# A change to a kernel

A Trainium2 kernel in raw Bass for eight cores. Each change is traced through the code before it is run; then its result is given, and at the end why.

## The inputs

From the reference program:

~~~python
D_MODEL = 1024
BATCH = 4
SEQ = 4096
DEPTH = 1
CHUNK = 64
LEFT_CHUNKS = 8
BAND = (LEFT_CHUNKS + 1) * CHUNK
D_MIX = D_MODEL
D_ATTN = D_MIX // 2
HEAD_DIM = 64
N_HEADS = D_ATTN // HEAD_DIM
D_CONV = D_MIX - D_ATTN
CONV_GROUPS = 8
CONV_WIDTH = 31
MAX_REL = 128
D_FF = 2816
D_IN = 3 * D_ATTN + 2 * D_CONV
EPS = 1e-6
NEG_INF = -1e30
kernel_name = "hymba_conformer_chunk_attn_conv_block"
def setup_inputs(seed: int = 0) -> dict:
    key = jax.random.key(seed)
    ks = jax.random.split(key, 20)
    L = DEPTH
    f32 = jnp.float32
    def normal(k, shape, scale):
        return jax.random.normal(k, shape, f32) * scale
    def gain(k, shape):
        return 1.0 + 0.02 * jax.random.normal(k, shape, f32)
    return {
        "x": jax.random.normal(ks[0], (BATCH, SEQ, D_MODEL), f32),
        "ffn1_norm": gain(ks[1], (L, D_MODEL)),
        "ffn1_gate": normal(ks[2], (L, D_MODEL, D_FF), D_MODEL ** -0.5),
        "ffn1_up": normal(ks[3], (L, D_MODEL, D_FF), D_MODEL ** -0.5),
        "ffn1_down": normal(ks[4], (L, D_FF, D_MODEL), D_FF ** -0.5),
        "mix_norm": gain(ks[5], (L, D_MODEL)),
        "w_in": normal(ks[6], (L, D_MODEL, D_IN), D_MODEL ** -0.5),
        "rel_bias": normal(ks[7], (L, 2 * MAX_REL + 1, N_HEADS), 0.1),
        "dw_kernel": normal(ks[8], (L, CONV_WIDTH, D_CONV), CONV_WIDTH ** -0.5),
        "dw_bias": normal(ks[9], (L, D_CONV), 0.02),
        "conv_ln_g": gain(ks[10], (L, D_CONV)),
        "conv_ln_b": normal(ks[11], (L, D_CONV), 0.02),
        "w_out": normal(ks[12], (L, D_MIX, D_MODEL), D_MIX ** -0.5),
        "ffn2_norm": gain(ks[13], (L, D_MODEL)),
        "ffn2_gate": normal(ks[14], (L, D_MODEL, D_FF), D_MODEL ** -0.5),
        "ffn2_up": normal(ks[15], (L, D_MODEL, D_FF), D_MODEL ** -0.5),
        "ffn2_down": normal(ks[16], (L, D_FF, D_MODEL), D_FF ** -0.5),
        "final_norm": gain(ks[17], (D_MODEL,)),
    }
~~~

## The kernel

This version passes the check below. Parts that the changes do not touch are left out, as marked.

~~~python
import numpy as np
from collections import namedtuple
from contextlib import ExitStack
import concourse.bass as bass
import concourse.mybir as mybir
from concourse.bass_utils import run_bass_kernel_spmd
F32 = mybir.dt.float32
BF16 = mybir.dt.bfloat16
AF = mybir.ActivationFunctionType
ALU = mybir.AluOpType
D = 1024
DFF = 2816
EPS = 1e-6
HALF = [(0, 12), (12, 10)]
CS_GAIN = 0
CS_DWB = 32
CS_LNG = 64
CS_LNB = 96
CS_RB = 128
CS_N = 136
CC_U = 5
CC_S = 0
CC_I = 80 * CC_U
CC_O = CC_I + 128
CC_N = CC_O + 128
C2_N = 80 * (16 - CC_U)
FB = [[[(1, 2, 0), (1, 2, 0)], [(3, 4), (3, 4)]], [[(0, 1, 2), (1, 2)], [(3, 4), (3, 4)]]]
COLS = [[(384, 512), (0, 512), (0, 512), (0, 512), (0, 512)], [(0, 512), (0, 512), (0, 512), (0, 512), (0, 384)]]
OWN = [(1, 2), (3, 4)]
XS = [0, 1, 2, 0, 1]
HS = [0, 1, 2, 0, 2]
KS = [0, 1, 2, 0, 1]
CSTEPS = [(144, 128), (128, 112)]
CFRONT = [(16, 0), (0, 0)]
HIST = 4
TABLES = 4
RAW = [(1, 2), (0, 1, 2)]
CONVS = [[3,3],[2,3]]
AFFINE = [[(3,),(3,)],[(3,),(3,)]]
ENDS = [((0, 256), (256, 512)), ((0, 256), (256, 384))]
STEPS = [
    ([(-1, 0, 512, 0)], (0, 128, 256), (448,)),
    ([(0, 0, 512, 0)], (0, 256, 128), ()),
    ([(-4, 0, 128, 0), (-2, 0, 384, 128)], None, (64, 448)),
    ([(-3, 0, 256, 0), (2, 256, 512, 256)], (256, 512, 128), (192,)),
    ([(3, 384, 512, 0), (1, 128, 512, 128)], (0, 384, 0), ()),
]
STEPS_FRONT = [
    ([(-1, 0, 512, 0)], (0, 128, 256), (448,)),
    ([(0, 0, 512, 0)], (0, 256, 128), ()),
    ([(1, 128, 512, 128)], (128, 384, 128), ()),
    ([(2, 256, 512, 256)], (256, 512, 128), ()),
    ([(3, 384, 512, 0)], (0, 128, 128), ()),
]
STEPS_SHORT = [
    ([(-1, 0, 384, 0)], (0, 128, 256), ()),
    ([(0, 0, 384, 0)], (0, 256, 128), ()),
    ([(-4, 0, 128, 0), (-2, 0, 384, 128)], None, (64, 448)),
    ([(-3, 0, 256, 0), (2, 256, 384, 256)], (256, 384, 128), (192,)),
    ([(1, 128, 384, 128)], (128, 384, 128), ()),
]
def steps_of(part, b):
    if part == 0 and b == 1:
        return STEPS_FRONT
    if part == 1 and b == 4:
        return STEPS_SHORT
    return STEPS
def step_columns(pieces):
    return min(c for _, _, _, c in pieces), max(c + q1 - q0 for _, q0, q1, c in pieces)
def width(part, b):
    return COLS[part][b][1] - COLS[part][b][0]
def blk(b):
    return (b - 1) % 2
ADDED = {(0, 0, 3): 7, (0, 0, 4): 4, (0, 2, 2): 4, (0, 2, 4): 4, (0, 1, 1): 6, (0, 1, 3): 6, (0, 3, 1): 6, (0, 3, 3): 6,
         (1, 0, 2): 4, (1, 0, 3): 7, (1, 0, 4): 4, (1, 2, 2): 4, (1, 2, 4): 4, (1, 1, 1): 6, (1, 1, 3): 6, (1, 3, 1): 6,
         (1, 3, 3): 6}
LAG = 2
EARLY = [[4,4],[4,6]]
AHEAD = [[7, 7], [4, 4]]
SHARE = [[[3, 2, 2, 2], [3, 2, 2, 2]], [[3, 3, 3, 3], [2, 2, 1, 1]]]
SPOTS = [4, 4, 1, 3, 0, 2]
def attention_plan(front, bs, ahead, fill):
    out = []
    steps = [(0, 0, 0)] * front + [(b, j, s) for b in bs for j in range(4) for s in range(5)]
    last = [s == (4 if b > 0 else 0) for b, j, s in steps]
    nq = 0
    def scores(upto):
        nonlocal nq
        while nq < min(upto, len(steps)):
            out.append(("qk",) + steps[nq])
            nq += 1
    scores(2)
    out += ahead
    late = None
    for e in range(len(steps) + LAG + 5):
        k = e - LAG
        if e < len(steps):
            out.append(("ex",) + steps[e])
            out.append(("em",) + steps[e])
        if late is not None and e == late[2] + 2:
            out.append(("nl",) + late[:2])
        if late is not None and e == late[2] + 3:
            out += [("nx",) + late[:2], ("at",) + late[:2]]
            late = None
        if 0 <= k < len(steps) and last[k]:
            out.append(("pv",) + steps[k])
            late = steps[k][:2] + (e,)
            out.append(("oc",) + late[:2])
            scores(e + 3)
            out += fill[k]
        elif 0 <= k < len(steps):
            scores(e + 3)
            out.append(("pv",) + steps[k])
            out += fill[k]
        else:
            scores(e + 3)
    return out
def added(part, w, b):
    return ADDED.get((part, w, b), 0)
def make_plan(part):
    P = []
    fa, fb, fc = FB[part][0][0]
    def gu(f, b, pc, f2):
        if part == 0 and b == 0 and f2 == 1:
            return
        P.append(("gu", f, b, pc, f2))
        taken(f, b, pc, f2)
    def taken(f, b, pc, f2):
        if f == 0 and b in RAW[part]:
            P.extend([("gx", f, b, pc, f2), ("gs", f, b, pc, f2), ("gy", f, b, pc, f2), ("gm", f, b, pc, f2)])
        else:
            P.extend([("gs", f, b, pc, f2), ("gm", f, b, pc, f2)])
    def sq(w, b, *kcs):
        for k in kcs:
            P.append(("sq", w, b, k))
            if 0 < k < added(part, w, b):
                P.append(("sa", w, b, k))
    def st(w, b, *kcs):
        P.extend(("st", w, b, k) for k in kcs if k >= added(part, w, b) - 1)
    def rs(w, b):
        P.append(("rs", w, b))
    def ap(w, b, *kcs):
        P.extend(("ap", w, b, k) for k in kcs)
    def ffn(sb, f):
        bs = FB[part][sb][f]
        if sb == 0 and f == 0:
# ... lines 147 to 195 left out
            for pc in range(3 if part == 1 else 0):
                for f2 in range(2):
                    gu(0, fc, pc, f2)
            first = 3
        elif f == 0:
            u = 0
# ... lines 202 to 220 left out
            for pc in range(3):
                for f2 in range(2):
# ... lines 223 to 225 left out
                    u += 1
            first = 3
        else:
            nb = bs[1]
# ... lines 230 to 239 left out
            gu(1, bs[0], 1, 1)
            front = len(bs) == 3
            for pc in range(2):
                for f2 in range(2):
                    if front and pc == 0:
                        sq(2, 0, *range(4 * f2, 4 * f2 + 4))
                    gu(1, nb, pc, f2)
                    if front and pc == 0:
                        st(2, 0, *range(4 * f2, 4 * f2 + 4))
                    if front and pc == 0 and f2 == 1:
                        rs(2, 0)
                    if front and pc == 1 and f2 == 0:
                        ap(2, 0, *range(8))
            for pc in range(2 if front else 0):
                for f2 in range(2):
                    gu(1, 0, pc, f2)
            first = 2
        for hf, (f0, nf) in enumerate(HALF):
            for pc in range(f0 // 2, (f0 + nf) // 2):
                if pc < first:
                    continue
                for b in bs:
# ... lines 262 to 269 left out
            else:
                last_down(sb, f, [(b,) for b in bs] if len(bs) == 2 else [(1,), (2,), (0,)] if part == 1 else [(1, 0), (2,)])
    def dn(f, b, hf, dg, dm2):
        if part == 0 and b == 0 and dm2 == 0:
            return
        P.append(("dn", f, b, hf, dg, dm2))
        P.append(("rr", f, b, hf, dg, dm2))
# ... lines 277 to 295 left out
    def last_down(sb, f, groups):
# ... lines 297 to 302 left out
        for gi, group in enumerate(groups):
# ... lines 304 to 308 left out
            for i in range(6):
# ... lines 310 to 316 left out
                if i == 0:
                    for a in done:
                        st(nw, a, 6, 7)
                        rs(nw, a)
                behind = len(done) == 2 or (done == (1,) and nw == 3)
                if not behind or i > 0:
                    for b in group:
# ... lines 324 to 326 left out
                if 1 <= i <= 4:
                    n = len(aps) // 4
                    for a, k in aps[n * i - n:n * i]:
                        ap(nw, a, k)
# ... lines 331 to 337 left out
        def stats(n):
            nonlocal k
            for t, i in norm[k:k + n]:
                P.append(("th", t, i))
                if (t, i) == (0, 7):
                    P.append(("rt", 0))
            k += n
# ... lines 345 to 374 left out
    def uc(b, c):
        P.extend([("uc", b, c), ("us", b, c), ("um", b, c)])
    def mix(sb):
        b0, b1 = OWN[sb]
        late = 0 if sb == 0 and part == 1 else b1
        sq(1, late, 6, 7)
        P.append(("uc", b0, 0))
        st(1, late, 6, 7)
        rs(1, late)
        ap(1, late, 0, 1, 2)
        P.extend([("uv", b0, 0), ("us", b0, 0), ("um", b0, 0)])
        ap(1, late, 3, 4, 5)
        uc(b0, 1)
        ap(1, late, 6, 7)
        if sb == 1:
            P.append(("hc",))
        if sb == 1 or part == 0:
            uc(b0, 2)
        tb = [("tb", sb, n) for n in range(TABLES)]
        if sb == 0 and part == 0:
# ... lines 395 to 400 left out
            uc(0, 2)
            P.append(tb[1])
            uc(b0, 3)
            uc(b1, 3)
            P.append(tb[2])
        elif sb == 0:
            uc(b1, 0)
            uc(b1, 1)
            uc(0, 0)
            P.append(("mv", sb, 0))
            uc(b0, 2)
            P.append(tb[0])
            uc(b1, 2)
            uc(0, 2)
            P.append(tb[1])
            uc(b0, 3)
            uc(b1, 3)
            P.append(tb[2])
        else:
            uc(b1, 0)
            uc(b1, 1)
            P.append(("mv", sb, 0))
            P.append(tb[0])
            uc(b1, 2)
            P.append(tb[1])
            uc(b0, 3)
            P.append(tb[2])
            uc(b1, 3)
        P.append(("mv", sb, 1))
        P.extend(tb[3:])
        if sb == 0:
            P.append(("hs",))
        front = 1 if part == 0 and sb == 0 else 0
        later = [(b1, which, j) for which in (1, 0) for j in range(4)]
        later += [(b1, 2, j) for j in range(width(part, b1) // 128)]
        early = later[:EARLY[part][sb]]
        later = later[len(early):]
        keys = [(b0, 1, j) for j in range(4)] + early[:4]
        rest = [(b0, 0, j) for j in range(4)] + [(b0, 2, j) for j in range(4)] + early[4:]
        if front:
            pj = [(0, 1, j) for j in range(4)] + keys
            pj += [x for j in range(4) for x in (rest[j], (0, 0, j))] + [(0, 2, 3)] + rest[4:]
        elif sb == 0:
            pj = [(0, 1, j) for j in range(4)] + keys + rest[:4] + [(0, 2, j) for j in range(4)] + rest[4:]
        else:
            pj = keys + rest
        n = 0
        ln = 0
        done = 0
        for k, g in enumerate(pj):
            P.extend([("pj",) + g + (4 + k % 4, 0), ("pj",) + g + (4 + k % 4, 1)])
            small = front and g[0] == 0
            P.append(("pe",) + g + (1 if n < 16 or small or k >= len(pj) - 3 else (k + 1) % 2,))
            if n == 16 and not small:
                if ln == 0:
                    P.extend([("cx", sb, 14), ("cx", sb, 15), ("lm", sb), ("lr", sb)])
                    norm = norm_pieces(sb)
                    groups = sum(not (front and x[0] == 0) for x in pj[k + 1:])
                else:
                    upto = min(len(norm), -(-len(norm) * ln // groups))
                    P.extend(x for piece in norm[done:upto] for x in piece)
                    done = max(done, upto)
                ln += 1
            for _ in range(0 if k < (3 if front else 1) else 1 if small else CONVS[part][sb]):
                if n < 16:
                    conv(sb, n)
                    n += 1
        P.extend(x for piece in norm[done:] for x in piece)
        P.append(("co", sb))
        fill = [[] for _ in range(42)]
        ahead = []
        places = [-1] * AHEAD[part][sb]
        for pair, n in enumerate(SHARE[part][sb]):
            places += sorted(front + 5 * pair + SPOTS[i] for i in range(n))
        for k, g in enumerate(later):
            for piece in range(2):
                e = places[2 * k + piece]
                at = ahead if e < 0 else fill[e]
                at.append(("pj",) + g + (6 + k % 2, piece))
            at.append(("pe",) + g + (1,))
        for d in range(8):
            fill[front + 22 + 2 * d].append(("wo", b0, d, (4, 5, 6, 7), 6 + d % 2))
            fill[front + 23 + 2 * d] += [("wo", b0, d, (0, 1, 2, 3), 6 + d % 2), ("wr", b0, d, 6 + d % 2)]
        fill[front + 39] += [("sq", 2, b0, k) for k in range(4)]
        P.extend(attention_plan(front, (b0, b1), ahead, fill))
        for d in range(3):
            P.append(("wo", b1, d, (4, 5, 6, 7, 0, 1, 2), d))
            if d == 1:
                st(2, b0, 0, 1, 2, 3)
                sq(2, b0, 4, 5, 6, 7)
        for d in range(3):
            P.extend([("wo", b1, d, (3,), d), ("wr", b1, d, d)])
        st(2, b0, 4, 5, 6, 7)
        rs(2, b0)
        k = 0
        for d in range(3, 8):
            P.append(("wo", b1, d, (4, 5, 6, 7, 0, 1, 2, 3), d % 4))
            n = (1, 2, 1, 2, 1)[d - 3]
            ap(2, b0, *range(k, k + n))
            k += n
            P.append(("wr", b1, d, d % 4))
            if front:
                for d2 in ((0,), (1, 2), (3,), (4, 5), (6, 7))[d - 3]:
                    P.extend([("wo", 0, d2, (4, 5, 6, 7, 0, 1, 2, 3), 4 + d2 % 2), ("wr", 0, d2, 4 + d2 % 2)])
        ap(2, b0, 7)
    def norm_pieces(sb):
        out = []
        for i in range(4):
            out += [[("ls", sb, i)], [("lx", sb, i)]]
            if i > 0:
                out[-2].append(("lc", sb, i - 1))
            if i in AFFINE[part][sb]:
                out.append([("lg", sb, i)])
            elif CFRONT[part][sb]:
                out[-1].append(("lg", sb, i))
        return out + [[("lc", sb, 3)]]
    def conv(sb, n):
        P.extend([("cv", sb, n), ("ce", sb, n), ("cb", sb, n)])
        if n + TABLES < 16:
            P.append(("tb", sb, n + TABLES))
        P.append(("cd", sb, n))
        if n >= 2:
            P.append(("cx", sb, n - 2))
# ... lines 524 to 543 left out
PLANS = [make_plan(part) for part in range(2)]
def sb_of(b):
    return 0 if b < 3 else 1
Programs = namedtuple("Programs", "pe act dve pool sp")
def build_nc():
    nc = bass.Bass("TRN2", target_bir_lowering=False)
    def din(name, shape):
        return nc.dram_tensor(name, list(shape), F32, kind="ExternalInput").ap()
# ... lines 552 to 561 left out
    gmv_d = [[nc.dram_tensor("gmv%d%d" % (sb, i), [128 * 2368], BF16).ap() for i in range(2)] for sb in range(2)]
    cmv_d = [nc.dram_tensor("cmv%d" % sb, [128, 8, 512], BF16).ap() for sb in range(2)]
    cmvM_d = nc.dram_tensor("cmvM", [128, 8, 64], BF16).ap()
    xm_d = nc.dram_tensor("xm", [128, 8, 128], F32).ap()
    part_d = nc.dram_tensor("part", [1, 1], mybir.dt.int32, kind="ExternalInput").ap()
    yout_d = nc.dram_tensor("yout", [5, 128, 4096], F32, kind="ExternalOutput").ap()
    with ExitStack() as es:
        def sb_t(name, shape, dt):
            return es.enter_context(nc.sbuf_tensor(name, list(shape), dt))
        def sem(name):
            return es.enter_context(nc.semaphore(name))
# ... lines 573 to 576 left out
        V = sb_t("V", [128, 3, 4, 4, 192], BF16)
# ... lines 578 to 581 left out
        E = sb_t("E", [128, 8, 384], BF16)
# ... lines 583 to 590 left out
        sp2 = [es.enter_context(nc.psum_tensor("psS%d" % i, [128, 2, 512], F32)) for i in range(2)]
        pso = [es.enter_context(nc.psum_tensor("psO%d" % i, [128, 512], F32)) for i in range(4)]
        ps = [sp2[0][:, 0, :], sp2[0][:, 1, :], sp2[1][:, 0, :], sp2[1][:, 1, :]] + [t[:, :] for t in pso]
        def carve(off, nbytes, dt):
            a = scr[:, off // 4:(off + nbytes) // 4]
            return a if dt is F32 else a.bitcast(dt)
        AT = carve(0, 36864, BF16).rearrange("p (b f t) -> p b f t", b=3, f=12)
# ... lines 598 to 606 left out
        PN = 6
# ... lines 608 to 695 left out
        def program(part):
            PLAN = PLANS[part]
            N = {}
            count = {}
            for it in PLAN:
# ... lines 701 to 707 left out
                key = it
                if kind == "pj":
                    if it[5] == 1:
                        N[it[:4]] = count.get("pj", 0)
                        count["pj"] = count.get("pj", 0) + 1
                    continue
                if kind in ("pe", "wr"):
# ... lines 715 to 724 left out
            SQUARES = [it for it in PLAN if it[0] in ("sq", "sh")]
            def norm_n(w, b):
                return N["rs", w, b]
            def rstd_of(i):
                return sums[:, 0, :] if i == 2 else rstd[:, i % 2, :]
            UNIT = {N[it]: it for it in PLAN if it[0] in ("gu", "uc")}
            def gate_bank_free(h, u):
                if u >= 2 and ("gx",) + UNIT[u - 2][1:] in N:
                    h.wait_ge(v_gx, N[("gx",) + UNIT[u - 2][1:]] + 1)
                elif u >= 2:
                    h.wait_ge(v_pr, u - 1)
            def up_bank_free(h, u):
                if u >= 2 and ("gy",) + UNIT[u - 2][1:] in N:
                    h.wait_ge(v_gy, N[("gy",) + UNIT[u - 2][1:]] + 1)
                elif u >= 2:
                    h.wait_ge(v_pr, u - 1)
            def gate_of(u):
                return second[:, u - 2, :] if u in (2, 3) else tmp[:, u % 2, :]
            def up_done(u):
                return 2 * u + 2 if u > 1 else u + 3
            def gate_done(u):
                return 2 * u + 1 if u > 1 else u + 1
            first_of = FB[part][0][0][0]
            front_of = FB[part][0][0][1]
            def wd(b):
                return width(part, b)
            def by_chunk(flat, n):
                return flat[:, 0:32 * n].rearrange("p (h c t) -> p h c t", h=8, c=4)
            def by_half(flat, n):
                return flat[:, 0:32 * n].rearrange("p (i h c t) -> p i h c t", i=2, h=8, c=2)
# ... lines 755 to 759 left out
            def unit_sums(sb, n0, n1):
                n = 2 * csteps[sb]
                if n0 < cunits[sb]:
                    flat = acc[sb][:, n0 * n:n1 * n]
                else:
                    flat = accM[:, (n0 - cunits[sb]) * n:(n1 - cunits[sb]) * n]
                return flat.rearrange("p (r t) -> p r t", t=csteps[sb])
            def sums_of(sb, i):
                n0, n1, k = 4 * i, 4 * i + 4, cunits[sb]
                return [unit_sums(sb, a, b) for a, b in ((n0, min(n1, k)), (max(n0, k), n1)) if a < b]
            def kept(sb, n):
                m = 4 * csteps[sb]
                i = n % ckept[sb]
                return cbl[:, i * m:(i + 1) * m].rearrange("p (i r t) -> p i r t", i=2, r=2)
            def hidden(f, b, kc):
                if part == 0 and b == 0 and f == 1:
                    return hM[:, kc // 2, kc % 2, :]
                return hb[:, HS[b], kc, COLS[part][b][0]:COLS[part][b][1]]
            def resid(f, b, kc):
                if part == 0 and b == 0 and f == 1:
                    return xM[:, kc, :]
                return xres[:, XS[b], kc, COLS[part][b][0]:COLS[part][b][1]]
            def tiles(b):
                return range(COLS[part][b][0] // 128, COLS[part][b][1] // 128)
            def squares_free(h, q):
                key = SQUARES[q]
                if key[0] == "sq" and key[3] < added(part, key[1], key[2]) - 1:
                    h.wait_ge(v_sa, N["sa", key[1], key[2], max(key[3], 1)] + 1)
                else:
                    h.wait_ge(st_mm, N[("st" if key[0] == "sq" else "th",) + key[1:]] + 1)
            def end_chunk(i):
                return (i + 2) % 8
            for i in range(6):
                N["dn", 1, 4, 1, 1 + i // 2, i % 2] = N["dh", i, 1]
            def query(b, j):
                return qM[:, j, :] if b == 0 else qT[:, blk(b), j, 0:wd(b)]
            def evac(h, key):
                key = ("pe",) + key
                h.wait_ge(a_pj if N[key + ("by",)] == "pea" else v_pj, N[key] + 1)
            GU_LOADS = []
            D_LOADS = []
            GU_FREE = []
            D_FREE = []
            for sb in range(2):
                b0, b1 = OWN[sb]
                for f in range(2):
                    GU_LOADS += [wgu_d[f][i] for i in range(11)]
# ... lines 807 to 810 left out
                    if f == 0:
                        GU_LOADS += [win_d[i] for i in range(5)] + [wout_d[i] for i in range(2)]
                        GU_FREE += [(pr_mm, 2 * (N["uc", b1, c] + 1)) for c in (1, 3)]
                        GU_FREE += [(pj_mm, N["pj", b1, which, tiles(b1)[-1] if which == 2 else 3] + 1)
                                    for which in (1, 0, 2)]
                        GU_FREE += [(wo_mm, N["wo", 0 if part == 0 and sb == 0 else b1, d] + 1) for d in (3, 7)]
            GU_SB = 29
            def gu_at(sb, f, pc):
                return GU_SB * sb + 18 * f + pc
            def gu_wait(h, p):
                h.wait_ge(s_gu[p % 3], 16 * (p // 3 + (p % 3 > 0)))
            def d_wait(h, p):
                h.wait_ge(s_d[p % 3], 16 * (p // 3 + 1))
            def d_buf(p):
                if p % 3 == 2:
                    return gP[:, 0:3072]
                return dr[:, (p % 3) * 3072:(p % 3 + 1) * 3072]
            def values(slot, tt):
                return V[:, slot, tt, :, :].rearrange("p j (x d) -> p j x d", x=3)[:, :, 0:3:2, :]
            def key_tile(b, m):
                return (KS[b - 1], m + 4) if m < 0 else (KS[b], m)
            def pe(h):
                seen = set()
                def first(*key):
                    new = key not in seen
                    seen.add(key)
                    return new
                h.wait_ge(v_set, 1)
                for it in PLAN:
# ... lines 840 to 843 left out
                    elif kind == "st":
                        w, b, kc = it[1:]
                        i = norm_n(w, b)
                        bank = 6 + i % 2
                        n = added(part, w, b)
                        if kc == max(n - 1, 0):
# ... lines 850 to 855 left out
                        else:
                            h.wait_ge(a_sq, N["sq", w, b, kc] + 1)
                        h.matmul(ps[bank][:, 0:wd(b)], lhsT=onesS[:, :], rhs=sq[:, N["sq", w, b, kc] % 4, 0:wd(b)],
                                 start=(kc == max(n - 1, 0)),
                                 stop=(kc == 7)).then_inc(st_mm, 1)
                    elif kind in ("gu", "gv"):
                        f, b, pc, f2 = it[1:]
                        sb = sb_of(b)
                        u = N["gu", f, b, pc, f2]
                        p = gu_at(sb, f, pc)
                        wv = gur[:, p % 3, :].rearrange("p (u k c) -> p u k c", u=2, k=8)
                        if p > 1 and first("gl", p):
                            gu_wait(h, p)
                        if f == 1 and b == OWN[sb][0] and pc == 0:
                            h.wait_ge(v_wr, N["wr", OWN[sb][1], 5 + 2 * f2] + 1)
                        new = first("gu", f, b)
                        i = norm_n(0 if f == 0 else 2, b)
                        if p == 0 and b == first_of:
# ... lines 874 to 900 left out
                        for half in (1,) if kind == "gv" else (0,) if ("gv",) + it[1:] in N else (0, 1):
                            if half == 0:
                                gate_bank_free(h, u)
                            else:
                                up_bank_free(h, u)
                            if p == 1 and first("gl", p, half):
                                if half == 0:
                                    h.wait_ge(s_g1, 16)
# ... lines 909 to 916 left out
                    elif kind == "dn":
                        f, b, hf, dg, dm2 = it[1:]
                        sb = sb_of(b)
                        f0, nf = HALF[hf]
                        w = N[it]
                        p = sb * 16 + f * 8 + hf * 4 + dg
                        wv = d_buf(p)[:, 0:nf * 256].rearrange("p (f c) -> p f c", f=nf)
                        if first("dl", p):
                            d_wait(h, p)
                        if first("dn", f, b, hf):
                            h.wait_ge(v_pr, N["gu", f, b, (f0 + nf) // 2 - 1, 1] + 1)
                        if f == 1 and hf == 0 and dg == 0 and dm2 == 0:
# ... lines 929 to 931 left out
                        if w >= 2:
                            h.wait_ge(v_rr, w - 1)
                        a = FB[part][sb][f].index(b)
                        if part == 0 and b == 0:
                            for dm in range(2):
# ... lines 937 to 946 left out
                    elif kind == "dh":
# ... lines 948 to 952 left out
                        wv = d_buf(p)[:, 0:nf * 256].rearrange("p (f c) -> p f c", f=nf)
                        if first("dl", p):
                            d_wait(h, p)
                        h.wait_ge(v_rr, w - 1)
# ... lines 957 to 969 left out
                    elif kind in ("uc", "uv"):
                        b, c = it[1:]
                        sb = sb_of(b)
                        u = N["uc", b, c]
                        p = gu_at(sb, 0, 11 + c // 2)
                        wv = gur[:, p % 3, :].rearrange("p (k c) -> p k c", k=8)
                        if first("gl", p):
                            gu_wait(h, p)
                        h.wait_ge(v_pr, u - 1)
                        new = first("uc", b)
                        c0 = 448 if part == 1 and b == 0 else COLS[part][b][0]
                        c1 = COLS[part][b][1]
# ... lines 982 to 994 left out
                        for ab in (1,) if kind == "uv" else (0,) if ("uv",) + it[1:] in N else (0, 1):
# ... lines 996 to 1001 left out
                            mm.then_inc(pr_mm, 1)
                    elif kind == "pj":
                        b, which, j, bank, piece = it[1:]
                        sb = sb_of(b)
                        p = gu_at(sb, 0, (14, 13, 15)[which])
                        wv = gur[:, p % 3, :].rearrange("p (k c) -> p k c", k=8)
                        if first("gl", p):
                            gu_wait(h, p)
                        if first("pj", b):
                            h.wait_ge(v_ap, 8 * (norm_n(1, b) + 1))
                        n = N[it[:4]]
                        if piece == 1:
                            pass
                        elif first("pjb", sb, bank):
                            if bank < 6:
                                h.wait_ge(v_rr, DN_BEFORE[sb])
                            else:
                                h.wait_ge(a_ln, norm_n(1, 4 if sb == 1 else 2 if part == 0 else 0) + 1)
                        else:
                            evac(h, PJ_USED[n])
                        for kc in range(4 * piece, 4 * piece + 4):
                            if which < 2:
                                mm = h.matmul(ps[bank][:, 0:wd(b)], lhsT=wv[:, kc, j * 128:(j + 1) * 128],
                                              rhs=hidden(0, b, kc), start=(kc == 0), stop=(kc == 7))
                            else:
                                mm = h.matmul(ps[bank], lhsT=hb[:, HS[b], kc, j * 128:(j + 1) * 128],
                                              rhs=wv[:, kc, :], start=(kc == 0), stop=(kc == 7))
                        if piece == 1:
                            mm.then_inc(pj_mm, 1)
                    elif kind == "qk":
                        b, j, s = it[1:]
                        sb = sb_of(b)
                        e = N[it]
                        if s == 0:
                            for jj in (j,) if b > 0 else range(4):
                                evac(h, (b, 0, jj))
                                evac(h, (b, 1, jj))
                        if j == 0 and s == 0 and b != OWN[sb][1]:
                            h.wait_ge(v_lm, 4 * (sb + 1))
                        if e >= 2:
                            h.wait_ge(a_ex, e - 1)
                        for hd in range(2):
                            po = hd * 64
                            if b == 0:
                                for jj in range(4):
                                    mm = h.matmul(sp2[e % 2][:, hd, jj * 128:(jj + 1) * 128],
                                                  lhsT=kT[po:po + 64, 0, jj, 384:512], rhs=qM[po:po + 64, jj, :],
                                                  start=True, stop=True, skip_group_check=True)
                                continue
                            for m, q0, q1, c0 in steps_of(part, b)[s][0]:
                                slot, tt = key_tile(b, m)
                                mm = h.matmul(sp2[e % 2][:, hd, c0:c0 + q1 - q0],
                                              lhsT=kT[po:po + 64, slot, j, tt * 128:(tt + 1) * 128],
                                              rhs=qT[po:po + 64, blk(b), j, q0:q1], start=True, stop=True,
                                              skip_group_check=True)
                        mm.then_inc(qk_mm, 1)
                    elif kind == "pv":
                        b, j, s = it[1:]
                        h.wait_ge(v_em, N["em", b, j, s] + 1)
                        a = N["oc", b, j]
                        if j == 0:
                            for tt in tiles(b) if b == 0 else [m for m, _, _, _ in steps_of(part, b)[s][0] if m >= 0]:
                                evac(h, (b, 2, tt))
                        pb = Pt[N["ex", b, j, s] % PN]
                        for hd in range(2):
                            if s == 0 and a >= 1:
                                h.wait_ge(v_oc, 2 * a - 1 + hd)
                            if b == 0:
                                for jj in range(4):
                                    mm = h.matmul(ps[4 + hd][:, jj * 128:(jj + 1) * 128],
                                                  lhsT=V[:, 0, 3, jj, hd * 64:hd * 64 + 128],
                                                  rhs=pb[:, hd, jj * 128:(jj + 1) * 128], start=True, stop=True,
                                                  skip_group_check=True)
                                continue
                            for m, q0, q1, c0 in steps_of(part, b)[s][0]:
                                slot, tt = key_tile(b, m)
                                mm = h.matmul(ps[4 + hd][:, q0:q1], lhsT=V[:, slot, tt, j, hd * 64:hd * 64 + 128],
                                              rhs=pb[:, hd, c0:c0 + q1 - q0], start=(s == 0), stop=(s == 4), skip_group_check=True)
                        mm.then_inc(pv_mm, 1)
                    elif kind == "cv":
                        sb, n = it[1:]
                        k = N[it]
                        c, q = n // 4, n % 4
                        steps = csteps[sb]
                        h.wait_ge(v_tb, k + 1)
                        if n in (0, 8):
                            h.wait_ge(s_gp[n // 8], 16 * (sb + 1))
                        if n == 0:
                            h.wait_ge(v_pr, N["um", OWN[sb][1], 3] + 1)
                        if n >= 2:
                            h.wait_ge(a_ce, k - 1)
                        for r in range(2):
                            for d in range(5):
                                mm = h.matmul(ps[n % 2][:, r * steps:(r + 1) * steps], lhsT=tbl[:, n % TABLES, 5 * r + d, :],
                                              rhs=by_half(gP, HIST + steps)[:, c // 2, 2 * q + r, c % 2, HIST - d:HIST + steps - d],
                                              start=(d == 0), stop=(d == 4), skip_group_check=True)
                        mm.then_inc(cv_mm, 1)
                    elif kind == "cx":
                        sb, n = it[1:]
                        k = N[it]
                        h.wait_ge(a_cb, k + 1)
                        h.wait_ge(v_cd, k + 1)
                        for r in range(2):
                            mm = h.matmul(ps[2][:, 0:2 * csteps[sb]], lhsT=onesC, rhs=kept(sb, n)[:, :, r, :],
                                          start=(n == 0 and r == 0), stop=(n == 15 and r == 1))
                        mm.then_inc(cx_mm, 1)
                    elif kind == "wo":
                        b, d, kcs, bank = it[1:]
                        sb = sb_of(b)
                        p = gu_at(sb, 0, 16 + d // 4)
                        wv = gur[:, p % 3, :].rearrange("p (k c) -> p k c", k=8)
                        if first("gl", p):
                            gu_wait(h, p)
                        if first("wo", b):
                            if b == 0:
                                h.wait_ge(s_cm, 16)
                            else:
                                h.wait_ge(s_co, 16 * (sb + 1))
                            if b == OWN[sb][0]:
                                for tt in tiles(OWN[sb][1])[-2:]:
                                    evac(h, (OWN[sb][1], 2, tt))
                        if kcs[0] == 4:
                            if b == 0:
                                if d < 2:
                                    h.wait_ge(v_oc, 2 * (N["oc", 2, 3] + 1))
                                else:
                                    h.wait_ge(v_wr, N["wr", 0, d - 2] + 1)
                            elif blk(b) == 0 and d >= 2:
                                h.wait_ge(v_wr, N["wr", b, d - 2] + 1)
                            elif blk(b) == 1 and d < 4:
                                h.wait_ge(a_ex, N["ex", b, 3, 4] + 1)
                            elif blk(b) == 1:
                                h.wait_ge(v_wr, N["wr", b, d - 4] + 1)
                        for kc in kcs:
                            if kc < 4 and first("coA", b, kc):
                                h.wait_ge(v_at, 2 * (N["at", b, 0 if b == 0 else kc] + 1))
                            if kc < 4:
                                rhs = coAM[:, kc, :, :] if b == 0 else coA[:, blk(b), kc, 0:wd(b)]
                            elif b == 0:
                                rhs = coM[:, :, kc - 4, :].rearrange("p h (k t) -> p k h t", k=2)
                            else:
                                rhs = by_chunk(coC[sb], cmain[sb])[:, :, kc - 4, blk(b) * 64:blk(b) * 64 + wd(b) // 8].rearrange(
                                    "p h (k t) -> p k h t", k=wd(b) // 64)
                            mm = h.matmul(ps[bank][:, 0:wd(b)], lhsT=wv[:, kc, (d % 4) * 128:(d % 4 + 1) * 128], rhs=rhs,
                                          start=(kc == 4), stop=(kc == 3))
                        if kcs[-1] == 3:
                            mm.then_inc(wo_mm, 1)
            TH0 = [0, 6]
            TH1 = [7, 5]
            PJ_USED = {}
            used = {}
            for it in PLAN:
                if it[0] == "pj" and it[5] == 0:
                    PJ_USED[N[it[:4]]] = used.get(it[4])
                    used[it[4]] = it[1:4]
            DN_BEFORE = [N["rr", 0, 2 if part == 0 else 0, 1, 3, 1] + 1, N["rr", 0, 4, 1, 3, 1] + 1]
            def act(h):
                h.wait_ge(v_set, 1)
                tl = 0
                for it in PLAN:
                    kind = it[0]
                    if kind == "tl":
                        if tl:
                            h.wait_ge(a_tl, tl)
                        tl += 1
                        h.activation(out=tiny[:, 1:2], in_=tiny[:, 0:1], func=AF.Ln).then_inc(a_tl, 1)
                    elif kind == "ts":
                        h.wait_ge(a_tl, tl)
                        tl += 1
                        h.activation(out=tiny[:, 1:2], in_=tiny[:, 0:1], func=AF.Silu).then_inc(a_tl, 1)
                    elif kind == "sq":
                        w, b, kc = it[1:]
                        q = N[it]
                        if w == 0:
                            h.wait_ge(s_x[XS[b]][kc // 2], 16 * (sb_of(b) + 1))
                        elif w == 2:
                            h.wait_ge(v_wr, N["wr", b, kc] + 1)
                        else:
                            h.wait_ge(v_rr, N["rr", w // 2, b, 1, kc // 2, 1 if part == 0 and b == 0 else kc % 2] + 1)
                        if q >= 4:
                            squares_free(h, q - 4)
                        h.activation(out=sq[:, q % 4, 0:wd(b)], in_=resid(w // 2, b, kc), func=AF.Square).then_inc(a_sq, 1)
                    elif kind == "sh":
                        t, k = it[1:]
                        q = N[it]
                        if k < 6:
                            h.wait_ge(v_rr, N["rh", k, t] + 1)
                        else:
                            h.wait_ge(v_rr, N["rr", 1, 4, 1, 0, k - 6] + 1)
                        squares_free(h, q - 4)
                        t0, t1 = ENDS[part][t]
                        h.activation(out=sq[:, q % 4, 0:t1 - t0], in_=xres[:, XS[4], end_chunk(k), t0:t1],
                                     func=AF.Square).then_inc(a_sq, 1)
                    elif kind == "rt":
                        t = it[1]
                        i = N[it]
                        t0, t1 = ENDS[part][t]
                        rt = rstd[:, N["rt", 0] % 2, t0:t1]
                        h.wait_ge(st_mm, N["th", t, TH1[t]] + 1)
                        h.wait_ge(v_ap, 8 * (N["rt", 0] - 1))
                        h.activation(out=rt, in_=ps[6 + i % 2][:, 0:t1 - t0], func=AF.Ln, bias=EPS).then_inc(a_ln, 1)
                        h.wait_ge(a_ln, i + 1)
# ... lines 1204 to 1239 left out
                    elif kind == "pe":
                        b, which, j, k = it[1:]
                        if k % 2:
                            continue
                        bank = PJ_BANK[b, which, j]
                        h.wait_ge(pj_mm, N["pj", b, which, j] + 1)
                        if part == 0 and b == 3 and which == 2:
                            for p in range(2):
                                h.wait_ge(s_om[p], 16)
                        if which == 0:
                            h.mul(out=query(b, j), in_=ps[bank][:, 0:wd(b)], mul=0.125).then_inc(a_pj, 1)
                        elif which == 1:
                            h.copy(out=kT[:, KS[b], j, COLS[part][b][0]:COLS[part][b][1]],
                                   in_=ps[bank][:, 0:wd(b)]).then_inc(a_pj, 1)
                        else:
                            h.copy(out=values(KS[b], j),
                                   in_=ps[bank].rearrange("p (j h d) -> p j h d", j=4, h=2)).then_inc(a_pj, 1)
                    elif kind == "ex":
                        b, j, s = it[1:]
                        e = N[it]
# ... lines 1260 to 1333 left out
            PJ_BANK = {it[1:4]: it[4] for it in PLAN if it[0] == "pj"}
            def dve(h):
# ... lines 1336 to 1341 left out
                for it in PLAN:
# ... lines 1343 to 1382 left out
                    elif kind == "gm":
# ... lines 1384 to 1386 left out
                        if f == 0 and b in RAW[part]:
                            h.wait_ge(v_gy, N[("gy",) + it[1:]] + 1)
                            h.wait_ge(a_pr, u + 1)
                            h.tensor_tensor(out=AT[:, FB[part][0][f].index(b), ft, :], in0=raw_up[:, u % 2, :],
                                            in1=gate_of(u), op=ALU.mult).then_inc(v_pr, 1)
                            continue
                        h.wait_ge(pr_mm, 2 * u + 2)
                        h.wait_ge(a_pr, u + 1)
                        if part == 0 and b == 0:
                            h.tensor_tensor(out=AT[:, FB[part][0][f].index(0), ft:ft + 2, 0:128],
                                            in0=ps[2 * (u % 2) + 1][:, 0:256].rearrange("p (f t) -> p f t", f=2),
                                            in1=tmp[:, u % 2, 0:256].rearrange("p (f t) -> p f t", f=2),
                                            op=ALU.mult).then_inc(v_pr, 1)
                            continue
                        h.tensor_tensor(out=AT[:, FB[part][sb_of(b)][f].index(b), ft, 0:wd(b)], in0=ps[2 * (u % 2) + 1][:, 0:wd(b)],
                                        in1=tmp[:, u % 2, 0:wd(b)], op=ALU.mult).then_inc(v_pr, 1)
                    elif kind == "sa":
# ... lines 1404 to 1445 left out
                    elif kind == "um":
# ... lines 1447 to 1457 left out
                        else:
                            gv = by_half(g, HIST + csteps[sb_of(b)])[:, c // 2]
                            t0 = HIST if b == 0 else HIST + cfront[sb_of(b)] + blk(b) * 64
                            nk = wd(b) // 64
                            if part == 0 and b == 0:
# ... lines 1463 to 1514 left out
                    elif kind == "pe":
                        b, which, j, k = it[1:]
                        if k % 2 == 0:
                            continue
                        bank = PJ_BANK[b, which, j]
                        h.wait_ge(pj_mm, N["pj", b, which, j] + 1)
                        if which == 0:
                            h.tensor_scalar(out=query(b, j), in0=ps[bank][:, 0:wd(b)], scalar1=0.125, scalar2=None,
                                            op0=ALU.mult).then_inc(v_pj, 1)
                        elif which == 1:
                            h.tensor_copy(out=kT[:, KS[b], j, COLS[part][b][0]:COLS[part][b][1]],
                                          in_=ps[bank][:, 0:wd(b)]).then_inc(v_pj, 1)
                        else:
                            h.tensor_copy(out=values(KS[b], j),
                                          in_=ps[bank].rearrange("p (j h d) -> p j h d", j=4, h=2)).then_inc(v_pj, 1)
                    elif kind == "em":
                        b, j, s = it[1:]
                        e = N[it]
# ... lines 1533 to 1547 left out
                    elif kind == "oc":
                        b, j = it[1:]
                        a = N[it]
                        n = 512 if b == 0 else wd(b)
                        h.wait_ge(pv_mm, N["pv", b, j, 0 if b == 0 else 4] + 1)
                        if a >= 1:
                            h.wait_ge(v_at, 2 * a)
# ... lines 1555 to 1626 left out
                    elif kind == "wr":
                        b, d, bank = it[1:]
                        xo = resid(1, b, d)
                        if b == 0 and d == 0:
                            h.wait_ge(s_xm, 16)
                        h.wait_ge(wo_mm, N["wo", b, d] + 1)
                        h.tensor_tensor(out=xo, in0=ps[bank][:, 0:wd(b)], in1=xo, op=ALU.add).then_inc(v_wr, 1)
            def pool(h):
                gi, di = 1, 0
# ... lines 1636 to 1648 left out
                def d_load(p):
                    src, cols = D_LOADS[p]
                    if p >= 3:
                        h.wait_ge(*D_FREE[p - 3])
                    if p in (8, 24):
                        h.wait_ge(cv_mm, 16 * (p // 16 + 1))
                    h.dma_start(out=d_buf(p)[:, 0:cols], in_=src).then_inc(s_d[p % 3], 16)
                def gu_loads(n):
                    nonlocal gi
                    for _ in range(n):
                        if gi < 2 * GU_SB:
                            gu_load(gi)
                            gi += 1
                def d_loads(n):
                    nonlocal di
                    for _ in range(n):
                        if di < len(D_LOADS):
                            d_load(di)
                            di += 1
# ... lines 1668 to 1687 left out
                def load(b, *parts):
                    c0, c1 = COLS[part][b]
                    for p in parts:
                        h.dma_start(out=xres[:, XS[b], 2 * p:2 * p + 2, c0:c1],
                                    in_=xin_d[b, :, 1024 * p:1024 * (p + 1)].rearrange("p (k t) -> p k t", k=2)[:, :, c0:c1]
                                    ).then_inc(s_x[XS[b]][p], 16)
# ... lines 1694 to 1785 left out
            def _(h):
                with h.If(h.value_load(part_d[0:1, 0:1]) == 0):
                    programs[0].pe(h)
                with h.Else():
                    programs[1].pe(h)
            @block.scalar
            def _(h):
                with h.If(h.value_load(part_d[0:1, 0:1]) == 0):
                    programs[0].act(h)
                with h.Else():
                    programs[1].act(h)
            @block.vector
            def _(h):
                with h.If(h.value_load(part_d[0:1, 0:1]) == 0):
                    programs[0].dve(h)
                with h.Else():
                    programs[1].dve(h)
            @block.gpsimd
            def _(h):
                with h.If(h.value_load(part_d[0:1, 0:1]) == 0):
                    programs[0].pool(h)
                with h.Else():
                    programs[1].pool(h)
            @block.sync
            def _(h):
                with h.If(h.value_load(part_d[0:1, 0:1]) == 0):
                    programs[0].sp(h)
                with h.Else():
                    programs[1].sp(h)
    return nc
def _prep_shared(inp):
# ... lines 1817 to 1860 left out
    S = np.zeros((16, 8, 32, 40), f)
# ... lines 1862 to 1866 left out
    S = S.reshape(128, 1280)
    cc[:, CC_S:CC_S + 80 * CC_U] = S[:, 0:80 * CC_U]
    cc[:, CC_I:CC_I + 128] = np.repeat(np.repeat(np.eye(16, dtype=f), 8, axis=0), 8, axis=1)
    cc[:, CC_O:CC_O + 128] = np.tile(np.eye(8, dtype=f), (16, 16)) / 512
# ... lines 1871 to 1885 left out
def _place(n):
    t = np.arange(n)
    tok = np.empty(n, np.int64)
    tok[(t // 64) * 64 + (t % 8) * 8 + (t % 64) // 8] = t
    return tok
# ... lines 1891 to 1911 left out
_NC_CACHE = {}
# ... lines 1913 to 1932 left out
~~~

## The check

Each version is built for the chip and then run in the instruction-level simulator with its race detector on. The run must end, and the outputs must be finite and agree with the reference within bounds. A version can fail by a data race, a semaphore race, a deadlock, NaN or inf, wrong values, a read of memory that it has not written, or a refusal by the build. The simulator fills memory that was never written with NaN and refuses most reads of bytes that still belong to an earlier tile.

## Change 1, to the kernel above

~~~diff
--- before.py
+++ after.py
@@ -75,6 +75,7 @@
          (1, 0, 2): 4, (1, 0, 3): 7, (1, 0, 4): 4, (1, 2, 2): 4, (1, 2, 4): 4, (1, 1, 1): 6, (1, 1, 3): 6, (1, 3, 1): 6,
          (1, 3, 3): 6}
 LAG = 2
+PRE = 2
 EARLY = [[4,4],[4,6]]
 AHEAD = [[7, 7], [4, 4]]
 SHARE = [[[3, 2, 2, 2], [3, 2, 2, 2]], [[3, 3, 3, 3], [2, 2, 1, 1]]]
@@ -89,12 +90,13 @@
         while nq < min(upto, len(steps)):
             out.append(("qk",) + steps[nq])
             nq += 1
-    scores(2)
+    nq = PRE
+    scores(PRE + 2)
     out += ahead
     late = None
     for e in range(len(steps) + LAG + 5):
         k = e - LAG
-        if e < len(steps):
+        if PRE <= e < len(steps):
             out.append(("ex",) + steps[e])
             out.append(("em",) + steps[e])
         if late is not None and e == late[2] + 2:
@@ -444,6 +446,7 @@
             pj = [(0, 1, j) for j in range(4)] + keys + rest[:4] + [(0, 2, j) for j in range(4)] + rest[4:]
         else:
             pj = keys + rest
+        sooner = ([(0, 0, 0)] * front + [(b0, 0, s) for s in range(PRE)])[:PRE]
         n = 0
         ln = 0
         done = 0
@@ -461,6 +464,10 @@
                     P.extend(x for piece in norm[done:upto] for x in piece)
                     done = max(done, upto)
                 ln += 1
+                if ln == 3:
+                    P.extend((kind,) + x for x in sooner for kind in ("qk", "ex"))
+                if ln == 4:
+                    P.extend(("em",) + x for x in sooner)
             for _ in range(0 if k < (3 if front else 1) else 1 if small else CONVS[part][sb]):
                 if n < 16:
                     conv(sb, n)
~~~

### Trace

1. The hunks, in order.
 - `PRE = 2` is a new module constant.
 - In `attention_plan`, `nq = PRE` and `scores(PRE + 2)` make the plan start with score steps 2 and 3. `if PRE <= e < len(steps)` drops `ex`/`em` for steps 0 and 1.
 - In `mix`, `sooner` holds two step keys.
 - In the projection loop, `ln == 3` emits `qk`, `ex` for both keys and `ln == 4` emits `em`. The items touch `sp2[0]`, `sp2[1]` (banks 0-3), `Pt`, `qk_mm`, `a_ex`, `v_em`, and the `evac` waits on `a_pj`/`v_pj`.

2. Do the step numbers stay matched? With front, `steps` begins (0,0,0), (b0,0,0), and `sooner` is `([(0,0,0)] + [(b0,0,0),(b0,0,1)])[:2]`, the same pair. Without front both are (b0,0,0), (b0,0,1). Every step is still emitted once and in the same order, so `N["qk"]`, `N["ex"]` and `N["em"]` run on together and `e % 2` keeps its bank pair. `nq` is bound as `nonlocal` only inside `scores`, so the plain assignment in the enclosing function is legal Python. The numbering closes.

3. Do banks 0-3 clash with projections or convolutions at the new place? `pj` uses `4 + k % 4`, so banks 4-7. `cv` writes `ps[n % 2]` and `cx` writes `ps[2]`. Items at `ln == 3` come after all sixteen convolutions, and the first key's `h.wait_ge(v_lm, 4 * (sb + 1))` stands before its matmul. The body of `lm` is left out, as are the bodies of `ls`, `lx` and `lc`, so whether those touch bank 3 cannot be settled; the order with `lm` rests on that wait. Set aside.

4. Which projections must precede the moved `qk`? The lines are `if s == 0: for jj in (j,) if b > 0 else range(4): evac(h, (b, 0, jj)); evac(h, (b, 1, jj))`. `evac` waits for `N[key] + 1` increments of the `pe` counter. That `pe` waits `h.wait_ge(pj_mm, N["pj", b, which, j] + 1)`, and `pj_mm` is raised to that count only by the PE's matmul of that group. The PE runs `for it in PLAN` in order, so the `pj` has to come earlier in the plan than the `qk`.

5. Part 0, sb 0 (front). `pj` is (0,1,0..3) at k = 0-3; `keys` (1,1,0..3) at 4-7 and, with `EARLY[0][0] = 4`, (2,1,0..3) at 8-11; then (1,0,0), (0,0,0), (1,0,1), (0,0,1) and so on at 12-19.
 Convolutions: none for k < 3; one at k = 3 (small), n = 1; `CONVS[0][0] = 3` then gives n = 4, 7, 10, 13 after k = 4..7 and 16 after k = 8. The `n == 16 and not small` test stands before the convolution loop, so k = 8 (n = 13) does not count. k = 9 makes `ln` 1, k = 10 makes it 2, k = 11 makes it 3.
 The moved `qk` (0,0,0) is therefore emitted at k = 11. It waits for evacuations of (0,0,0), (0,0,1), (0,0,2), (0,0,3), whose matmuls stand at k = 13, 15, 17, 19, later in the same PE stream.

6. Can other increments meet that wait? The count needed is the ordinal of that very `pe` in its own engine's stream. That stream's evacuations are issued in plan order, and this `pe` cannot run before its `pj`. The preceding increments on the counter stop one short. The lines assigning `("by",)` are left out, but either choice counts this `pe` itself. The PE blocks, and the `pj` that would release it is behind it.

7. Part 1, sb 0. (0,1,·) at 0-3, (1,1,·) at 4-7, (2,1,·) at 8-11, (1,0,·) at 12-15. `CONVS[1][0] = 2` from k = 1 gives n = 16 after k = 8; `ln` reaches 3 at k = 11. The `qk` (1,0,0) needs (1,0,0), projected at k = 12. The same block occurs there, one group short.

8. sb 1, both parts. (3,1,·) at 0-3, (4,1,·) at 4-7, (3,0,·) at 8-11. `CONVS` is 3, n = 16 after k = 6, so `ln` is 3 at k = 9. (3,0,0) at k = 8 and (3,1,0) at k = 0 are already issued. This half closes, but the program never reaches it.

9. Weighing. Every core runs one of the two parts, and in both the PE stops in sb 0 on an evacuation whose own matmul follows in the same queue. No schedule avoids it. The bank question of step 3 is later and only possible. The forecast is a hang at the first moved `qk`.

Verdict before the run: it deadlocks (chance of passing: 3 in 100).

### Result

The version deadlocked.

~~~text
DeadlockException: Deadlock detected!
simulate(): machine quiescent with 5 timeline(s) still parked — deadlock:
  Core 0: PE waits for DVE, DVE waits for PE.
  The program has branches, so an instruction said to be still to come may never run.
  Core 0: PE is stuck at I-2546 (EventSemaphore, just after kernel.py:1031): v_pj (Sem186) is 10 and must be >= 12. DVE I-21663 (TensorScalarPtr, kernel.py:1529) would add 1, but comes 1 instruction after I-21662, where DVE is stuck; 85 more instructions would add to it.
  Core 0: DVE is stuck at I-21662 (EventSemaphore, just before kernel.py:1529): pj_mm (Sem156) is 12 and must be >= 13. PE I-2577 (Matmult, kernel.py:1031) would add 1, but comes 31 instructions after I-2546, where PE is stuck; 99 more instructions would add to it.
  Core 0: ACT is stuck at I-17664 (EventSemaphore, just before kernel.py:1271): qk_mm (Sem157) is 0 and must be >= 1. PE I-2562 (Matmult, kernel.py:1054) would add 1, but comes 16 instructions after I-2546, where PE is stuck; 160 more instructions would add to it.
  Core 0: PL is stuck at I-25654 (EventSemaphore, just before kernel.py:1655): pj_mm (Sem156) is 12 and must be >= 29. PE I-2577 (Matmult, kernel.py:1031) would add 1, but comes 31 instructions after I-2546, where PE is stuck; 99 more instructions would add to it.
  Core 0: SP is stuck at I-26017 (EventSemaphore, just before kernel.py:1734): a_lc (Sem176) is 0 and must be >= 4. ACT I-17678 (Activation, kernel.py:1338) would add 1, but comes 14 instructions after I-17664, where ACT is stuck; 15 more instructions would add to it.
~~~

## Trying a fix

Step 5 found it: PE wants `v_pj` 12, the evacuation of (0,0,0) at k = 13, while ten have run. DVE wants `pj_mm` 13 for (1,0,0) at k = 12, but PE has issued only 12 groups. ACT's missing `qk_mm` and the Pool and SP waits follow from that stop.

~~~diff
--- before.py
+++ after.py
@@ -465,8 +465,8 @@
                     done = max(done, upto)
                 ln += 1
-                if ln == 3:
-                    P.extend((kind,) + x for x in sooner for kind in ("qk", "ex"))
-                if ln == 4:
-                    P.extend(("em",) + x for x in sooner)
+                if k == len(pj) - 3:
+                    P.extend(("qk",) + x for x in sooner)
+                if k == len(pj) - 1:
+                    P.extend((kind,) + x for x in sooner for kind in ("ex", "em"))
             for _ in range(0 if k < (3 if front else 1) else 1 if small else CONVS[part][sb]):
                 if n < 16:
~~~

The early scores now stand at k = 22, 21, 13 or 15, after every query and key they await. `ex` and `em` follow the last evacuation and norm piece, so `v_em` still orders the first `pv` after all users of banks 4 and 5. Steps 0 and 1 remain ahead of `attention_plan`. The risk is a left-out body that shares banks 0 to 3 with the norm, or depends on the old item order. Chance of passing: 85 in 100.

The patched version passed the check.

The pass confirms the new order in the simulator; the patched version was not run on a chip. It cures the deadlock but orders more than needed. The waits of the moved `qk` need only the groups up to k = 19 in part 0's first half and up to k = 12 in part 1's, and the second half's `qk` was already legal at k = 9. `ex` and `em` follow the last group everywhere, although only part 1's second half has its last use of bank 4 or 5 there without a later wait that covers it. For bank 5's ACT evacuation in part 0's first half the forecast rests on `v_em`, which covers it only if `em`'s left-out lines wait for `ex`. The order does not need that guess: the `qk` of step 2 stands before the first `pv` and waits with `h.wait_ge(a_ex, e - 1)` for the first `ex`, which now follows that evacuation in ACT's queue.

## Why change 1 failed

PE walks `PLAN` in order, so a wait must not stand ahead, in PE's own queue, of the matmul that leads to its increment. Before the change `attention_plan` emitted every `qk`, after the whole first list of projections. A chip would hang as well, since the same wait blocks the queue holding its own release.

The early `em` opened a second hazard, which the deadlock hid. The first `pv` overwrites banks 4 and 5, so it has to follow their last evacuations. It waits on `v_em`, which covers DVE's evacuations only if they stand before that `em`.

The trace in hindsight. Step 5 decided it, and its positions hold when recounted; steps 4 and 7 hold as well. Step 6's "stop one short" counts the increments that precede that `pe` in the plan; the run stops two short, because the k = 12 group is stuck too. The deadlock settles nothing about the left-out lines of step 3.

The trace missed the hazard that the moved `em` opens. Step 8's "This half closes" is true of the waits of `qk` only, and is false for part 1 once the first `pv` is counted. In part 1's second half `em` stood at k = 10, while (4,0,0) and (4,0,1) use banks 4 and 5 at k = 16 and 17. The two groups put ahead of the first `pv` wait only for the evacuations of k = 14 and 15. In part 0's first half bank 4 was safe: the third group put ahead waits for a DVE evacuation that follows k = 24. Bank 5's evacuation at k = 21 is on ACT, after the moved `ex`, and no printed wait orders the first `pv` behind it. The failing version never reached these places; the patched version puts `ex` and `em` after them.

To carry over. When plan items are moved earlier, list every group their waits name and check that each group's matmul already precedes the new place in the same engine's queue, separately for each part and half. Here the front step needs four queries and four keys, while any other step with `s == 0` needs one of each. Then list what later items relied on the old place, such as the `pv` that follows `em`.
